# Ordering of the expert overflow (spill) path against the token-path residual and the next layer's gpsimd preloads

A Trainium2 kernel in raw Bass, reviewed for correctness before it was run.

## The reference

~~~python
import jax, jax.numpy as jnp
from jax import lax
import numpy as np
D_MODEL = 1024
BATCH = 1
SEQ = 128
DEPTH = 4
DEC_BATCH = 1
DEC_SEQ = 256
PAST_LEN = 128
GRID_W = 64
N_MIXERS = 3
N_POOL_LAYERS = (DEPTH + 2) // 3
N_MLSTM_LAYERS = (DEPTH + 1) // 3
N_MLA_LAYERS = DEPTH // 3
NORM_EPS = 1e-6
POOL_WINDOWS = (2, 4, 8, 16)
POOL_GROUPS = 4
POOL_GW = D_MODEL // POOL_GROUPS
MLSTM_HEADS = 4
MLSTM_DV = D_MODEL // MLSTM_HEADS
MLSTM_DK = MLSTM_DV // 2
MLSTM_CHUNK = 64
MLSTM_IN = 2 * MLSTM_HEADS * MLSTM_DK + 2 * MLSTM_HEADS * MLSTM_DV + 4 * MLSTM_HEADS
MLA_HEADS = 8
MLA_NOPE = 128
MLA_ROPE = 64
MLA_V = 128
MLA_Q_LORA = 512
MLA_KV_LORA = 256
MLA_IN = MLA_Q_LORA + MLA_KV_LORA + MLA_ROPE
ATTN_SCALE = (MLA_NOPE + MLA_ROPE) ** -0.5
ROPE_BASE = 10000.0
Q_BLOCK = 128
N_EXPERTS = 16
N_EXPERT_GROUPS = 4
EXPERTS_PER_GROUP = N_EXPERTS // N_EXPERT_GROUPS
TOP_K = 2
D_EXPERT = 256
kernel_name = "hybrid_pool_mlstm_mla_moe_diffusion_step"
def rmsnorm(x, g):
    xf = x.astype(jnp.float32)
    y = xf * lax.rsqrt(jnp.mean(xf * xf, axis=-1, keepdims=True) + NORM_EPS)
    return (y * g.astype(jnp.float32)).astype(x.dtype)
def ada_mod(cvec, w, b):
    m = jax.nn.silu(cvec) @ w + b
    return m.reshape(cvec.shape[0], 6, D_MODEL)
def modulate(h, shift, scale):
    return h * (1.0 + scale[:, None, :]) + shift[:, None, :]
def pool_mixer(h, w_pool, scale):
    B, N, D = h.shape
    hf = h.astype(jnp.float32)
    cs = jnp.pad(jnp.cumsum(hf, axis=1), ((0, 0), (1, 0), (0, 0)))
    t = jnp.arange(N)
    outs = []
    for g, w in enumerate(POOL_WINDOWS):
        lo = jnp.clip(t - w // 2, 0, N)
        hi = jnp.clip(t + w // 2, 0, N)
        cg = cs[:, :, g * POOL_GW:(g + 1) * POOL_GW]
        mean = (cg[:, hi] - cg[:, lo]) / (hi - lo).astype(jnp.float32)[None, :, None]
        outs.append(mean - hf[..., g * POOL_GW:(g + 1) * POOL_GW])
    pooled = jnp.stack(outs, axis=2).astype(h.dtype)
    y = jnp.einsum("bngc,gcd->bngd", pooled, w_pool).reshape(B, N, D)
    return y * scale
def mlstm_zero_state(b):
    return (jnp.zeros((b, MLSTM_HEADS, MLSTM_DK, MLSTM_DV), jnp.float32),
            jnp.zeros((b, MLSTM_HEADS, MLSTM_DK), jnp.float32),
            jnp.zeros((b, MLSTM_HEADS), jnp.float32))
def mlstm_chunkwise(q, k, v, i_raw, f_raw, state):
    C0, n0, m0 = (s.astype(jnp.float32) for s in state)
    B, H, N, _ = q.shape
    L = MLSTM_CHUNK
    nc = N // L
    def chunks(a):
        return jnp.moveaxis(a.reshape(a.shape[:2] + (nc, L) + a.shape[3:]), 2, 0)
    inputs = (chunks(q.astype(jnp.float32)), chunks(k.astype(jnp.float32)),
              chunks(v.astype(jnp.float32)), chunks(i_raw.astype(jnp.float32)),
              chunks(jax.nn.log_sigmoid(f_raw.astype(jnp.float32))))
    tri = jnp.tril(jnp.ones((L, L), dtype=bool))
    def step(carry, inp):
        C, n, m = carry
        qc, kc, vc, ic, lfc = inp
        b = jnp.cumsum(lfc, axis=-1)
        logD = jnp.where(tri, b[..., :, None] - b[..., None, :] + ic[..., None, :], -jnp.inf)
        log_state = b + m[..., None]
        m_t = jnp.maximum(log_state, jnp.max(logD, axis=-1))
        Dw = jnp.exp(logD - m_t[..., None])
        sw = jnp.exp(log_state - m_t)
        A = jnp.einsum("bhtd,bhsd->bhts", qc, kc) * Dw
        num = sw[..., None] * jnp.einsum("bhtd,bhde->bhte", qc, C) + jnp.einsum("bhts,bhse->bhte", A, vc)
        den = sw * jnp.einsum("bhtd,bhd->bht", qc, n) + jnp.sum(A, axis=-1)
        h = num / jnp.maximum(jnp.abs(den), jnp.exp(-m_t))[..., None]
        bL = b[..., -1]
        log_k = bL[..., None] - b + ic
        m_new = jnp.maximum(bL + m, jnp.max(log_k, axis=-1))
        kw = jnp.exp(log_k - m_new[..., None])
        decay = jnp.exp(bL + m - m_new)
        C_new = decay[..., None, None] * C + jnp.einsum("bhs,bhsd,bhse->bhde", kw, kc, vc)
        n_new = decay[..., None] * n + jnp.einsum("bhs,bhsd->bhd", kw, kc)
        return (C_new, n_new, m_new), h
    (C, n, m), hs = lax.scan(step, (C0, n0, m0), inputs)
    h = jnp.moveaxis(hs, 0, 2).reshape(B, H, N, MLSTM_DV)
    return h, (C, n, m)
def mlstm_mixer(h, w_in, b_gate, head_g, w_out, init_f, init_b):
    B, N, _ = h.shape
    hk, hv = MLSTM_HEADS * MLSTM_DK, MLSTM_HEADS * MLSTM_DV
    proj = h @ w_in
    def heads(a, d):
        return a.reshape(B, N, MLSTM_HEADS, d).transpose(0, 2, 1, 3)
    q = heads(proj[..., :hk], MLSTM_DK) * (MLSTM_DK ** -0.5)
    k = heads(proj[..., hk:2 * hk], MLSTM_DK)
    v = heads(proj[..., 2 * hk:2 * hk + hv], MLSTM_DV)
    o = proj[..., 2 * hk + hv:2 * hk + 2 * hv]
    g = (proj[..., 2 * hk + 2 * hv:].reshape(B, N, 4, MLSTM_HEADS) + b_gate).transpose(2, 0, 3, 1)
    h_f, st_f = mlstm_chunkwise(q, k, v, g[0], g[1], init_f)
    fl = lambda a: jnp.flip(a, axis=2)
    h_b, st_b = mlstm_chunkwise(fl(q), fl(k), fl(v), fl(g[2]), fl(g[3]), init_b)
    hs = h_f + fl(h_b)
    hs = hs * lax.rsqrt(jnp.mean(hs * hs, axis=-1, keepdims=True) + NORM_EPS)
    hs = hs.transpose(0, 2, 1, 3).reshape(B, N, hv) * head_g.astype(jnp.float32)
    y = (jax.nn.sigmoid(o.astype(jnp.float32)) * hs).astype(h.dtype) @ w_out
    return y, st_f, st_b
def rope_1d(x, pos):
    d = x.shape[-1]
    half = d // 2
    freq = jnp.power(ROPE_BASE, -jnp.arange(half, dtype=jnp.float32) / half)
    ang = pos.astype(jnp.float32)[:, None] * freq[None, :]
    shape = (x.shape[1],) + (1,) * (x.ndim - 3) + (d,)
    cos = jnp.concatenate([jnp.cos(ang), jnp.cos(ang)], -1).reshape(shape).astype(x.dtype)
    sin = jnp.concatenate([jnp.sin(ang), jnp.sin(ang)], -1).reshape(shape).astype(x.dtype)
    rot = jnp.concatenate([-x[..., half:], x[..., :half]], -1)
    return x * cos + rot * sin
def rope_axial(x, n):
    rows = n // GRID_W
    row = jnp.repeat(jnp.arange(rows), GRID_W)
    col = jnp.tile(jnp.arange(GRID_W), rows)
    r = MLA_ROPE // 2
    return jnp.concatenate([rope_1d(x[..., :r], row), rope_1d(x[..., r:], col)], -1)
def mla_project(h, w_in, q_g, kv_g, w_qb):
    B, N, _ = h.shape
    proj = h @ w_in
    q_lat = proj[..., :MLA_Q_LORA]
    ckv = rmsnorm(proj[..., MLA_Q_LORA:MLA_Q_LORA + MLA_KV_LORA], kv_g)
    kpe = proj[..., MLA_Q_LORA + MLA_KV_LORA:]
    q = (rmsnorm(q_lat, q_g) @ w_qb).reshape(B, N, MLA_HEADS, MLA_NOPE + MLA_ROPE)
    return q[..., :MLA_NOPE], q[..., MLA_NOPE:], ckv, kpe
def mla_expand(ckv, w_kvb):
    B, N, _ = ckv.shape
    kv = (ckv @ w_kvb).reshape(B, N, MLA_HEADS, MLA_NOPE + MLA_V)
    return kv[..., :MLA_NOPE], kv[..., MLA_NOPE:]
def block_attention(qn, qp, kn, kp, v):
    B, Nq, H, _ = qn.shape
    nb = Nq // Q_BLOCK
    qn_b = qn.reshape(B, nb, Q_BLOCK, H, MLA_NOPE).swapaxes(0, 1)
    qp_b = qp.reshape(B, nb, Q_BLOCK, H, MLA_ROPE).swapaxes(0, 1)
    def one(args):
        qnb, qpb = args
        s = (jnp.einsum("bqhd,bkhd->bhqk", qnb, kn) + jnp.einsum("bqhr,bkr->bhqk", qpb, kp))
        p = jax.nn.softmax(s.astype(jnp.float32) * ATTN_SCALE, axis=-1).astype(v.dtype)
        return jnp.einsum("bhqk,bkhd->bqhd", p, v)
    o = lax.map(one, (qn_b, qp_b))
    return o.swapaxes(0, 1).reshape(B, Nq, H * MLA_V)
def moe(h, w_router, b_router, wg, wu, wd):
    B, N, D = h.shape
    x = h.reshape(B * N, D)
    T = x.shape[0]
    scores = jax.nn.sigmoid((x @ w_router).astype(jnp.float32))
    sel = scores + b_router.astype(jnp.float32)
    gsc = jnp.sum(lax.top_k(sel.reshape(T, N_EXPERT_GROUPS, EXPERTS_PER_GROUP), 2)[0], axis=-1)
    best = jnp.argmax(gsc, axis=-1)
    in_group = (jnp.arange(N_EXPERTS) // EXPERTS_PER_GROUP)[None, :] == best[:, None]
    _, idx = lax.top_k(jnp.where(in_group, sel, -jnp.inf), TOP_K)
    w = jnp.take_along_axis(scores, idx, axis=-1)
    w = w / jnp.sum(w, axis=-1, keepdims=True)
    combine = jnp.sum(jax.nn.one_hot(idx, N_EXPERTS, dtype=jnp.float32) * w[..., None], axis=1)
    hid = jax.nn.silu(jnp.einsum("td,edf->tef", x, wg)) * jnp.einsum("td,edf->tef", x, wu)
    hid = hid * combine[..., None].astype(hid.dtype)
    y = jnp.einsum("tef,efd->td", hid, wd)
    return y.reshape(B, N, D)
def setup_inputs(seed: int = 0) -> dict:
    key = jax.random.key(seed)
    ks = jax.random.split(key, 32)
    f32 = jnp.float32
    def nrm(k, shape, scale):
        return jax.random.normal(k, shape, f32) * scale
    D = D_MODEL
    H = MLSTM_HEADS
    gate_off = jnp.array([0.0, 3.0, 0.0, 3.0], f32)[None, :, None]
    return {
        "x_prompt": nrm(ks[0], (BATCH, SEQ, D), 1.0),
        "x_sample": nrm(ks[1], (DEC_BATCH, DEC_SEQ, D), 1.0),
        "state_mlstm_C": nrm(ks[2], (DEC_BATCH, N_MLSTM_LAYERS, 2, H, MLSTM_DK, MLSTM_DV), 0.5),
        "state_mlstm_n": nrm(ks[3], (DEC_BATCH, N_MLSTM_LAYERS, 2, H, MLSTM_DK), 0.5),
        "state_mlstm_m": nrm(ks[4], (DEC_BATCH, N_MLSTM_LAYERS, 2, H), 0.5),
        "cache_mla_ckv": nrm(ks[5], (DEC_BATCH, N_MLA_LAYERS, PAST_LEN, MLA_KV_LORA), 1.0),
        "cache_mla_kpe": nrm(ks[6], (DEC_BATCH, N_MLA_LAYERS, PAST_LEN, MLA_ROPE), 1.0),
        "c": nrm(ks[7], (DEC_BATCH, D), 1.0),
        "c_ctx": nrm(ks[8], (D,), 1.0),
        "w_ada": nrm(ks[9], (DEPTH, D, 6 * D), 0.5 * D ** -0.5),
        "b_ada": nrm(ks[10], (DEPTH, 6 * D), 0.02),
        "norm_mix": 1.0 + nrm(ks[11], (DEPTH, D), 0.05),
        "norm_ffn": 1.0 + nrm(ks[12], (DEPTH, D), 0.05),
        "norm_final": 1.0 + nrm(ks[13], (D,), 0.05),
        "w_pool": nrm(ks[14], (N_POOL_LAYERS, POOL_GROUPS, POOL_GW, POOL_GW), POOL_GW ** -0.5),
        "pool_scale": 1.0 + nrm(ks[15], (N_POOL_LAYERS, D), 0.1),
        "w_mlstm_in": nrm(ks[16], (N_MLSTM_LAYERS, D, MLSTM_IN), D ** -0.5),
        "b_mlstm_gate": gate_off + nrm(ks[17], (N_MLSTM_LAYERS, 4, H), 0.1),
        "mlstm_head_g": 1.0 + nrm(ks[18], (N_MLSTM_LAYERS, H * MLSTM_DV), 0.05),
        "w_mlstm_out": nrm(ks[19], (N_MLSTM_LAYERS, H * MLSTM_DV, D), (H * MLSTM_DV) ** -0.5),
        "w_mla_in": nrm(ks[20], (N_MLA_LAYERS, D, MLA_IN), D ** -0.5),
        "mla_q_g": 1.0 + nrm(ks[21], (N_MLA_LAYERS, MLA_Q_LORA), 0.05),
        "mla_kv_g": 1.0 + nrm(ks[22], (N_MLA_LAYERS, MLA_KV_LORA), 0.05),
        "w_mla_qb": nrm(ks[23], (N_MLA_LAYERS, MLA_Q_LORA, MLA_HEADS * (MLA_NOPE + MLA_ROPE)), MLA_Q_LORA ** -0.5),
        "w_mla_kvb": nrm(ks[24], (N_MLA_LAYERS, MLA_KV_LORA, MLA_HEADS * (MLA_NOPE + MLA_V)), MLA_KV_LORA ** -0.5),
        "w_mla_out": nrm(ks[25], (N_MLA_LAYERS, MLA_HEADS * MLA_V, D), (MLA_HEADS * MLA_V) ** -0.5),
        "w_router": nrm(ks[26], (D, N_EXPERTS), D ** -0.5),
        "b_router": nrm(ks[27], (N_EXPERTS,), 0.01),
        "w_exp_gate": nrm(ks[28], (DEPTH, N_EXPERTS, D, D_EXPERT), D ** -0.5),
        "w_exp_up": nrm(ks[29], (DEPTH, N_EXPERTS, D, D_EXPERT), D ** -0.5),
        "w_exp_down": nrm(ks[30], (DEPTH, N_EXPERTS, D_EXPERT, D), D_EXPERT ** -0.5),
    }
def reference(x_prompt, x_sample, state_mlstm_C, state_mlstm_n, state_mlstm_m, cache_mla_ckv,
              cache_mla_kpe, c, c_ctx, w_ada, b_ada, norm_mix, norm_ffn, norm_final, w_pool,
              pool_scale, w_mlstm_in, b_mlstm_gate, mlstm_head_g, w_mlstm_out, w_mla_in, mla_q_g,
              mla_kv_g, w_mla_qb, w_mla_kvb, w_mla_out, w_router, b_router, w_exp_gate, w_exp_up,
              w_exp_down):
    x = x_prompt
    new_C, new_n, new_m, new_ckv, new_kpe = [], [], [], [], []
    for i in range(DEPTH):
        kind, j = i % N_MIXERS, i // N_MIXERS
        mod = ada_mod(c_ctx[None, :], w_ada[i], b_ada[i])
        h = modulate(rmsnorm(x, norm_mix[i]), mod[:, 0], mod[:, 1])
        if kind == 0:
            y = pool_mixer(h, w_pool[j], pool_scale[j])
        elif kind == 1:
            z = mlstm_zero_state(x.shape[0])
            y, st_f, st_b = mlstm_mixer(h, w_mlstm_in[j], b_mlstm_gate[j], mlstm_head_g[j],
                                        w_mlstm_out[j], z, z)
            new_C.append(jnp.stack([st_f[0], st_b[0]], axis=1))
            new_n.append(jnp.stack([st_f[1], st_b[1]], axis=1))
            new_m.append(jnp.stack([st_f[2], st_b[2]], axis=1))
        else:
            qn, qp, ckv, kpe = mla_project(h, w_mla_in[j], mla_q_g[j], mla_kv_g[j], w_mla_qb[j])
            kn, v = mla_expand(ckv, w_mla_kvb[j])
            y = block_attention(qn, qp, kn, kpe, v) @ w_mla_out[j]
            new_ckv.append(ckv)
            new_kpe.append(kpe)
        x = x + mod[:, None, 2] * y
        h = modulate(rmsnorm(x, norm_ffn[i]), mod[:, 3], mod[:, 4])
        x = x + mod[:, None, 5] * moe(h, w_router, b_router, w_exp_gate[i], w_exp_up[i], w_exp_down[i])
    y_prompt = rmsnorm(x, norm_final)
    new_state_mlstm_C = jnp.stack(new_C, axis=1)
    new_state_mlstm_n = jnp.stack(new_n, axis=1)
    new_state_mlstm_m = jnp.stack(new_m, axis=1)
    new_cache_mla_ckv = jnp.stack(new_ckv, axis=1)
    new_cache_mla_kpe = jnp.stack(new_kpe, axis=1)
    x = x_sample
    n_lat = x_sample.shape[1]
    for i in range(DEPTH):
        kind, j = i % N_MIXERS, i // N_MIXERS
        mod = ada_mod(c, w_ada[i], b_ada[i])
        h = modulate(rmsnorm(x, norm_mix[i]), mod[:, 0], mod[:, 1])
        if kind == 0:
            y = pool_mixer(h, w_pool[j], pool_scale[j])
        elif kind == 1:
            init_f = (state_mlstm_C[:, j, 0], state_mlstm_n[:, j, 0], state_mlstm_m[:, j, 0])
            init_b = (state_mlstm_C[:, j, 1], state_mlstm_n[:, j, 1], state_mlstm_m[:, j, 1])
            y, _, _ = mlstm_mixer(h, w_mlstm_in[j], b_mlstm_gate[j], mlstm_head_g[j],
                                  w_mlstm_out[j], init_f, init_b)
        else:
            qn, qp, ckv, kpe = mla_project(h, w_mla_in[j], mla_q_g[j], mla_kv_g[j], w_mla_qb[j])
            qp = rope_axial(qp, n_lat)
            kpe = rope_axial(kpe, n_lat)
            ckv_all = jnp.concatenate([cache_mla_ckv[:, j].astype(ckv.dtype), ckv], axis=1)
            kpe_all = jnp.concatenate([cache_mla_kpe[:, j].astype(kpe.dtype), kpe], axis=1)
            kn, v = mla_expand(ckv_all, w_mla_kvb[j])
            y = block_attention(qn, qp, kn, kpe_all, v) @ w_mla_out[j]
        x = x + mod[:, None, 2] * y
        h = modulate(rmsnorm(x, norm_ffn[i]), mod[:, 3], mod[:, 4])
        x = x + mod[:, None, 5] * moe(h, w_router, b_router, w_exp_gate[i], w_exp_up[i], w_exp_down[i])
    y_sample = rmsnorm(x, norm_final)
    return (y_prompt, y_sample, new_state_mlstm_C, new_state_mlstm_n, new_state_mlstm_m,
            new_cache_mla_ckv, new_cache_mla_kpe)
_drawn_inputs = setup_inputs
def setup_inputs(seed=0):
    import zlib
    import numpy as np
    out = dict(_drawn_inputs(seed))
    spreads = {}
    factors = {'state_mlstm_C': 2.676,
     'state_mlstm_n': 8.0,
     'state_mlstm_m': 3.853,
     'cache_mla_kpe': 3.232,
     'mla_q_g': 8.0}
    for name, (base, spread) in spreads.items():
        noise = np.random.default_rng([zlib.crc32(name.encode()), seed]).standard_normal(out[name].shape)
        drawn = base * np.exp(spread * noise) if base else spread * noise
        out[name] = __import__('jax').numpy.asarray(drawn.astype(out[name].dtype))
    for name, factor in factors.items():
        out[name] = (out[name] * factor).astype(out[name].dtype)
    return out
~~~

## The kernel before

This version failed with a data race:

~~~text
PsumBankConflict: PSUM bank conflict (core 0): DVE READ(bank4) and the earlier PE WRITE(bank4) both use PSUM bank 4, partitions 0-31, and nothing orders them: the earlier instruction is PE instruction #1391 and engine DVE is only synchronized with PE instructions through #1384. Two engines may not access one 2048-byte PSUM bank within the same 32-partition quadrant at the same time, reads included and whether or not their bytes overlap (here partitions 0-15 on PE and 0-127 on DVE): the bank is one single-ported RAM per partition and the hardware does not arbitrate. On trn2 the NEFF runs to completion and NRT reports TRAINIUM_NC_ERROR_TYPE_PSUM_COLLISION (NRT_EXEC_COMPLETED_WITH_ERR, code 1004), a colliding read can return corrupted data and a colliding Activation or DVE write is mostly dropped; measured for every pairing of a PE write, an Activation read or write and a DVE read or write in one block, clean across quadrants and across banks. Order the two with a semaphore wait, or put them on different banks. (neuron-cc's scheduler fences such pairs, in a pass concourse does not run; Tile serializes the accesses to each PSUM bank.)
Prior Instruction I-2202 :  PE Matmult out=[dt.float32@bank4_set+256:[[512, 16], [1, 128]]] in=[dt.float32@sb_ident_set:[[128, 128], [1, 128]], dt.float32@sb_arena_set+11696:[[15296, 128], [1, 16]]] start_tensor_calc=True stop_tensor_calc=True is_transpose=True tile_size=(128, 32) tile_position=(0, 0)  update:S[f_combT]++1
[cut]
~~~

Parts that the change does not touch are left out, as marked.

~~~python
from contextlib import ExitStack
import numpy as np
import concourse.bass as bass
from concourse import mybir
F32 = mybir.dt.float32
U32 = mybir.dt.uint32
ALU = mybir.AluOpType
ACT = mybir.ActivationFunctionType
AX = mybir.AxisListType
P = 128
D = 1024
KC = D // P
CTX, LAT = 128, 256
TOK = CTX + LAT
NT = TOK // P
SPAN = [(0, CTX), (CTX, TOK)]
LAYERS = 4
EPS = 1e-6
WINDOWS = (2, 4, 8, 16)
PAD = 8
HP = PAD + CTX + PAD + LAT + PAD
HP_AT = [PAD, PAD + CTX + PAD]
MH, DK, DV = 4, 128, 256
AH, NOPE, ROPE, VD = 8, 128, 64, 128
QL, KVL = 512, 256
PAST = 128
KEYS = CTX + PAST + LAT
SCALE = float((NOPE + ROPE) ** -0.5)
GRID_W = 64
NE, FE = 16, 256
UNROLL = 4
SLOTS = P
CAP = 60
NOWHERE = 5000.0
UNIT = 2048
RING = 3 * UNROLL
def constants():
# ... lines 38 to 50 left out
    ang = np.concatenate([np.tile(p[None, :].astype(np.float32) * freq[:, None], (2, 1)) for p in pos])
    trig = np.stack([np.tile(np.cos(ang), (2, 1)), np.tile(np.sin(ang), (2, 1))], 1).astype(np.float32)
# ... lines 53 to 64 left out
def build(nc, A, O, Xg, Yg):
    ctx = ExitStack()
    with ctx:
        def sb(name, shape):
            return ctx.enter_context(nc.sbuf_tensor("sb_" + name, shape, F32))
        def sem(name):
            return ctx.enter_context(nc.semaphore(name))
        ps = [ctx.enter_context(nc.psum_tensor(f"bank{i}", [P, 512], F32)) for i in range(8)]
# ... lines 73 to 98 left out
        slots = ctx.enter_context(nc.sbuf_tensor("sb_slots", [P, 2 * NT], U32))
        spill = ctx.enter_context(nc.sbuf_tensor("sb_spill", [P, 1], U32))
# ... lines 101 to 122 left out
        VX = DV + 1
# ... lines 124 to 183 left out
        pool_set = sem("pool_set"); vec_t = sem("vec_t"); vec_cols = sem("vec_cols")
        xt_full = sem("xt_full"); x_ready = sem("x_ready"); cond_ready = sem("cond_ready")
        slot_in = [sem(f"slot_in{i}") for i in range(RING)]
        ada_full = sem("ada_full"); mod_ready = sem("mod_ready"); ada_unit = sem("ada_unit")
# ... lines 188 to 220 left out
        f_w = sem("f_w"); f_gu = sem("f_gu"); f_cb = sem("f_cb"); f_sg = sem("f_sg"); f_hid = sem("f_hid")
        f_y = sem("f_y"); f_yused = sem("f_yused"); f_zero = sem("f_zero"); f_step = sem("f_step"); f_free = sem("f_free"); spill_done = sem("spill_done")
        yt_full = sem("yt_full"); yt_ready = sem("yt_ready"); out_y = sem("out_y")
        NCONST = 12
# ... lines 225 to 234 left out
        ADA_AT = [(0, 8), (8, 10), (10, 16), (16, 24)]
# ... lines 236 to 278 left out
        TURNS = (NE - 2) // UNROLL
# ... lines 280 to 314 left out
        def _(pe):
# ... lines 316 to 341 left out
            def project(r, src, ready, n_src):
                for i in range(4):
                    w = take().rearrange("p (k n) -> p k n", k=KC)
                    for b in range(2):
                        c = 2 * i + b
                        if c >= 4:
                            pe.wait_ge(x_ready, 8 * (r + 1) + c - 3)
                        for k in range(KC):
                            if c == 0:
# ... lines 351 to 353 left out
            def pool_mixer(r):
                w = take().rearrange("p (k n) -> p k n", k=KC)
                for c in range(KC):
                    g = c // 2
                    pe.wait_ge(pooled, 4 * (0 if r == 0 else 1) + g + 1)
                    if c >= 4:
                        pe.wait_ge(x_ready, 8 * (r + 1) + c - 3)
                    for k in range(2):
                        ins = mm(ps[c % 4][:, 0:TOK], w[:, 2 * g + k, (c % 2) * P:(c % 2 + 1) * P],
# ... lines 363 to 551 left out
                pe.wait_ge(rope_ready, 5)
                def scores(h, t):
                    c = NT * h + t
                    if c >= 3:
                        pe.wait_ge(e_ready, c - 2)
                    lo, hi = (0, CTX) if t == 0 else (CTX, KEYS)
                    b = ps[c % 3][:, 0:hi - lo]
                    o = (h % 2) * ROPE
                    mm(b, qnT[:, h, t * P:(t + 1) * P], knT[:, h, lo:hi], True, False)
                    mm(b, qpT[o:o + ROPE, h // 2, t * P:(t + 1) * P], kpT[o:o + ROPE, lo:hi], False, True)\
                        .then_inc(sc_full, 1)
                for t in range(NT):
                    scores(0, t)
                for h in range(AH):
                    for t in range(NT):
                        c = NT * h + t
                        pe.wait_ge(p_ready, c + 1)
                        if h and t == 0:
                            pe.wait_ge(pt_ready, 2 * h)
                        if t == 0:
                            ins = pe.transpose(ps[4][:, 256:384], pr[:, c % 2, 0:P], ident[:, :])
                        else:
                            for s in range(3):
                                bank, o = (ps[3], s * 256) if s < 2 else (ps[4], 0)
                                ins = pe.transpose(bank[:, o + (t - 1) * P:o + t * P], pr[:, c % 2, s * P:(s + 1) * P], ident[:, :])
                        ins.then_inc(pt_full, 1)
                        if h + 1 < AH:
                            scores(h + 1, t)
                    pe.wait_ge(pt_ready, 2 * (h + 1))
                    if h >= 2:
                        pe.wait_ge(oT_ready, h - 1)
                    b = ps[5 + h % 2]
                    mm(b[:, 0:CTX], vt[:, 0, h, :], prT[:, 768:896], True, True)
                    for s in range(3):
                        ins = mm(b[:, CTX:TOK], vt[:, 1 + s, h, :], prT[:, s * 256:(s + 1) * 256], s == 0, s == 2)
                    ins.then_inc(o_att, 1)
                pe.wait_ge(oT_ready, 8)
                project(r, hT, oT_ready, [8] * KC)
            def experts(L, n):
                pe.wait_ge(h_ready, 16 * (n + 1))
                for t in range(NT):
                    for k in range(KC):
                        ins = mm(ps[6][:, t * NE:(t + 1) * NE], hT[:, k, t * P:(t + 1) * P], w_rt[:, k, :], k == 0, k == KC - 1)
                ins.then_inc(rt_full, 1)
                for c in range(2 * NT):
                    for k in range(4):
                        ins = pe.transpose(ps[c][:, k * P:(k + 1) * P],
                                           hT[:, 4 * (c % 2) + k, (c // 2) * P:(c // 2 + 1) * P], ident[:, :])
                    ins.then_inc(ht_full, 1)
                if L + 1 < LAYERS:
                    ada(L + 1, *ADA_AT[1])
                pe.wait_ge(mask_ready, L + 1)
                pick = rt[:, 5, :]
                for t in range(NT + 1):
                    for q in range(min(t, NT - 1) + 1):
                        ins = mm(ps[6][:, 64 + t * NE:64 + (t + 1) * NE], tri[:, :] if q == t else ones[:, :],
                                 pick[:, q * NE:(q + 1) * NE], q == 0, q == min(t, NT - 1))
                ins.then_inc(pos_full, 1)
                if L + 1 < LAYERS:
                    ada(L + 1, *ADA_AT[2])
                u0 = moe_first[L]
                assert state["u"] == u0
                def turn_tokens(G, par):
                    pe.wait_ge(xg_in[par], G("in"))
                    for c in range(2):
                        for k in range(4):
                            ins = pe.transpose(ps[2 + c][:, k * P:(k + 1) * P], xg[:, par, (4 * c + k) * P:(4 * c + k + 1) * P],
                                               ident[:, :])
                        ins.then_inc(xt_full2, 1)
                def weights(u, it):
                    value = 16 * (u // RING + 1)
                    pe.wait_ge(slot_in[u % RING], value if it is None else it * 16 + value)
                    return slot(u)
                def gate_up(u, it, G, par):
                    pe.wait_ge(xa_ready, G + 1)
                    pe.wait_ge(xb_ready, G + 1)
                    for half in range(2):
                        w = weights(u + half, it).rearrange("p (k n) -> p k n", k=KC)
                        for k in range(KC):
                            ins = mm(ps[par][:, half * FE:(half + 1) * FE], xgT[:, par, k, :], w[:, k, :], k == 0, k == KC - 1)
                        ins.then_inc(gu_full, 1)
                def down(u, it, G, par):
                    pe.wait_ge(hid_ready, G + 1)
                    for f in range(2):
                        ins = pe.transpose(ps[4][:, f * P:(f + 1) * P], hid[:, par, f * P:(f + 1) * P], ident[:, :])
                    ins.then_inc(hidT_full, 1)
                    w = weights(u, it).rearrange("p (k n) -> p k n", k=2)
                    pe.wait_ge(hidT_ready, G + 1)
                    pe.wait_ge(yb_ready, G + 1)
                    for half in range(2):
                        for f in range(2):
                            ins = mm(ps[5 + half][:, :], hidT[:, f, :], w[:, f, half * 512:(half + 1) * 512], f == 0, f == 1)
                        ins.then_inc(yp_full, 1)
                def tokens_of(e, it):
                    v0 = 16 * ((NE * L + e) // 2 + 1)
                    turn_tokens(lambda _: v0 if it is None else it * (16 * UNROLL // 2) + v0, e % 2)
                def step(e, it):
                    G = NE * L + e if it is None else it * UNROLL + (NE * L + e)
                    gate_up(u0 + 2 + 3 * (e - 1), it, G, e % 2)
                    if e + 1 < NE:
                        tokens_of(e + 1, it)
                    down(u0 + 4 + 3 * (e - 1), it, G - 1, (e - 1) % 2)
                tokens_of(0, None)
                gate_up(u0, None, NE * L, 0)
                tokens_of(1, None)
                with pe.Fori(0, TURNS) as it:
                    for e in range(1, 1 + UNROLL):
                        step(e, it)
                for e in range(1 + TURNS * UNROLL, NE):
                    step(e, None)
                down(u0 + 3 * NE - 1, None, NE * L + NE - 1, 1)
                state["u"] = u0 + 3 * NE
                if L + 1 < LAYERS:
                    ada(L + 1, *ADA_AT[3])
                for t in range(NT):
                    pe.wait_ge(ys_ready, NT * L + t + 1)
                    for c in range(2):
                        for k in range(4):
                            ins = pe.transpose(ps[2 * t + c][:, k * P:(k + 1) * P], yg[:, t, 0, (4 * c + k) * P:(4 * c + k + 1) * P],
                                               ident[:, :])
                        ins.then_inc(yc_full, 1)
                pe.wait_ge(slots_ready, L + 1)
                over = pe.value_load(spill[0:1, 0:1], min_val=0, max_val=1)
                with pe.If(over > 0):
                    pe.wait_ge(f_comb, L + 1)
                    for t in range(NT):
                        ins = pe.transpose(ps[4][0:NE, t * P:(t + 1) * P], rt[:, 11, t * NE:(t + 1) * NE], ident[:, :])
                    ins.then_inc(f_combT, 1)
                    pe.wait_ge(f_rows, 16 * (L + 1))
                    pe.wait_ge(f_zero, L + 1)
                    with pe.Fori(0, NE) as it:
                        G = it + NE * L
                        for half in range(2):
                            pe.wait_ge(f_w, G * 48 + 16 * (half + 1))
                            w = wF.rearrange("p (k n) -> p k n", k=KC)
                            for f in range(2):
                                for k in range(KC):
                                    ins = mm(ps[2 * half + f][:, 0:TOK], w[:, k, f * P:(f + 1) * P], hT[:, k, :], k == 0, k == KC - 1)
                                ins.then_inc(f_gu, 1)
                        mm(ps[4][:, 0:TOK], ones[0:1, :], comb_row[0:1, bass.ds(it, 1), :].rearrange("p e t -> p (e t)"),
                           True, True).then_inc(f_cb, 1)
                        pe.wait_ge(f_w, G * 48 + 48)
                        pe.wait_ge(f_hid, G * 2 + 2)
                        w = wF.rearrange("p (k n) -> p k n", k=2)
                        for c in range(KC):
                            if c >= 2:
                                pe.wait_ge(f_yused, G * 8 + (c - 1))
                            for f in range(2):
                                ins = mm(ps[5 + c % 2][:, 0:TOK], w[:, f, c * P:(c + 1) * P], hidF[:, f, :], f == 0, f == 1)
                            ins.then_inc(f_y, 1)
                with pe.Else():
                    pe.sem_inc(f_combT, 1)
                    pe.sem_inc(f_gu, 4 * NE)
                    pe.sem_inc(f_cb, NE)
                    pe.sem_inc(f_y, 8 * NE)
            pe.wait_ge(const_in, 16 * NCONST)
            pe.wait_ge(rows_loaded, 160)
            pe.wait_ge(pool_set, 3)
            pe.transpose(ps[6][:, 0:124], rows_in[0:124, 0, :], ident[0:124, 0:124])
            pe.transpose(ps[6][:, 128:224], rows_in[0:96, 1, :], ident[0:96, 0:96])
            pe.transpose(ps[6][:, 256:352], rows_in[0:96, 2, :], ident[0:96, 0:96]).then_inc(vec_t, 1)
            pe.wait_ge(x_loaded, 16 * NT)
            for c in range(KC):
                if c >= 4:
                    pe.wait_ge(x_ready, c - 3)
                for t in range(NT):
                    ins = pe.transpose(ps[c % 4][:, t * P:(t + 1) * P], x_in[:, t, c * P:(c + 1) * P], ident[:, :])
                ins.then_inc(xt_full, 1)
            pe.wait_ge(vec_cols, 3)
            ada(0, 0, 24)
            for L in range(LAYERS):
                norm(2 * L)
                if L + 1 < LAYERS:
                    ada(L + 1, *ADA_AT[0])
                (pool_mixer, mlstm, mla)[L % 3](2 * L)
                norm(2 * L + 1)
                experts(L, 2 * L + 1)
            norm(2 * LAYERS)
            for t in range(NT):
                for half in range(2):
                    c = 2 * t + half
                    pe.wait_ge(h_scaled, 16 * (2 * LAYERS + 1))
                    if c >= 4:
                        pe.wait_ge(yt_ready, c - 3)
                    for k in range(4):
                        ins = pe.transpose(ps[c % 4][:, k * P:(k + 1) * P], hT[:, 4 * half + k, t * P:(t + 1) * P], ident[:, :])
                    ins.then_inc(yt_full, 1)
        @block.scalar
        def _(act):
            n_step = {"n": 0}
            def step(ins):
                ins.then_inc(act_step, 1)
                n_step["n"] += 1
            def settle():
                act.wait_ge(act_step, n_step["n"])
            act.dma_start(ident[:, :], A["k_ident"]).then_inc(const_in, 16)
            act.dma_start(rows_in[0:8, 0, :], A["c_ctx"].rearrange("(r n) -> r n", n=P)).then_inc(rows_loaded, 16)
            act.dma_start(rows_in[8:16, 0, :], A["c"].rearrange("a (r n) -> (a r) n", n=P)).then_inc(rows_loaded, 16)
            act.dma_start(rows_in[16:48, 0, :], A["norm_mix"].rearrange("l (r n) -> (l r) n", n=P)).then_inc(rows_loaded, 16)
            act.dma_start(rows_in[48:80, 0, :], A["norm_ffn"].rearrange("l (r n) -> (l r) n", n=P)).then_inc(rows_loaded, 16)
            act.dma_start(rows_in[80:88, 0, :], A["norm_final"].rearrange("(r n) -> r n", n=P)).then_inc(rows_loaded, 16)
            act.dma_start(rows_in[88:104, 0, :], A["pool_scale"].rearrange("l (r n) -> (l r) n", n=P)).then_inc(rows_loaded, 16)
            act.dma_start(rows_in[104:112, 0, :], A["mlstm_head_g"].rearrange("l (r n) -> (l r) n", n=P)).then_inc(rows_loaded, 16)
            act.dma_start(rows_in[112:116, 0, :], A["mla_q_g"].rearrange("l (r n) -> (l r) n", n=P)).then_inc(rows_loaded, 16)
            act.dma_start(rows_in[116:124, 0, :], A["state_mlstm_n"].rearrange("b l s h k -> (b l s h) k")).then_inc(rows_loaded, 16)
            act.dma_start(rows_in[0:96, 1:3, :],
                          A["b_ada"].rearrange("l (r n) -> (l r) n", n=P).rearrange("(a r) n -> r a n", a=2)).then_inc(rows_loaded, 16)
            for t in range(NT):
                src = A["x_prompt"][0] if t == 0 else A["x_sample"][0, (t - 1) * P:t * P]
                act.dma_start(x_in[:, t, :], src).then_inc(x_loaded, 16)
            act.dma_start(trig[:, :, :], A["k_trig"]).then_inc(const_in, 16)
            act.dma_start(rot[:, :], A["k_rot"]).then_inc(const_in, 16)
            act.dma_start(tri[:, :], A["k_tri"]).then_inc(const_in, 16)
            act.dma_start(base[:, :], A["k_base"].partition_broadcast(P)).then_inc(const_in, 16)
            act.dma_start(w_rt[:, :, :], A["w_router"].rearrange("(k p) n -> p k n", p=P)).then_inc(const_in, 16)
            act.dma_start(w_gt[:, :, :], A["w_mlstm_in"][0, :, 3072:3088].rearrange("(k p) n -> p k n", p=P)).then_inc(const_in, 16)
            act.dma_start(w_kp[:, :, :], A["w_mla_in"][0, :, 768:832].rearrange("(k p) n -> p k n", p=P)).then_inc(const_in, 16)
            act.dma_start(b_rt[:, :], A["b_router"].partition_broadcast(P)).then_inc(const_in, 16)
            act.dma_start(b_gt[:, :], A["b_mlstm_gate"].rearrange("l a h -> (l a h)").partition_broadcast(P)).then_inc(const_in, 16)
            act.dma_start(g_kv[:, :], A["mla_kv_g"][0].partition_broadcast(P)).then_inc(const_in, 16)
            with nc.allow_non_contiguous_dma(reason="eight floats"):
                act.dma_start(m0[:, :], A["state_mlstm_m"].rearrange("b l s h -> h (b l s)")).then_inc(const_in, 16)
            act.wait_ge(vec_cols, 1)
            cc = vecs[:, 0:16].rearrange("p (c k) -> p k c", c=2)
            act.wait_ge(const_in, 16 * NCONST)
            act.activation(cond[:, :, :], cc, ACT.Exp, scale=-1.0).then_inc(cond_ready, 1)
            def norm(n, bias, out):
                if n and n % 2 == 0:
                    act.wait_ge(spill_done, n // 2)
                for k in range(4):
                    act.wait_ge(x_ready, 8 * (n + 1) - 6 + 2 * k)
                    if n:
                        act.wait_ge(ms_full, n)
                    act.activation(sq[:, 2 * k:2 * k + 2, :], xT[:, 2 * k:2 * k + 2, :], ACT.Square).then_inc(sq_ready, 1)
                act.wait_ge(ms_full, n + 1)
                if n:
                    act.wait_ge(h_scaled, 16 * n)
                step(act.activation(rstd[:, :], ps[6][:, 0:TOK], ACT.Ln, bias=eps[:, 0:1]))
                settle()
                act.activation(rstd[:, :], rstd[:, :], ACT.Exp, scale=-0.5).then_inc(rstd_ready, 1)
                if bias is None:
                    return
                for k in range(KC):
                    for c in range(2):
                        act.wait_ge(h_scaled, 16 * n + 2 * k + c + 1)
                        o = out(k, c)
                        act.activation(o, hT[:, k, SPAN[c][0]:SPAN[c][1]], ACT.Identity, bias=bias[:, k, c:c + 1]).then_inc(h_ready, 1)
            def h_out(k, c):
                return hT[:, k, SPAN[c][0]:SPAN[c][1]]
            def hp_out(k, c):
                return hp[:, k, HP_AT[c]:HP_AT[c] + SPAN[c][1] - SPAN[c][0]]
# ... lines 803 to 912 left out
            def experts(L, n):
# ... lines 914 to 930 left out
                def step(e, it):
                    G = NE * L + e if it is None else it * UNROLL + (NE * L + e)
# ... lines 933 to 951 left out
                with act.If(over > 0):
                    with act.Fori(0, NE) as it:
                        G = it + NE * L
# ... lines 955 to 981 left out
        def _(v):
# ... lines 983 to 993 left out
            for c in range(KC):
                v.wait_ge(xt_full, c + 1)
                v.tensor_copy(xT[:, c, :], ps[c % 4][:, 0:TOK]).then_inc(x_ready, 1)
            v.wait_ge(vec_cols, 3)
            v.wait_ge(cond_ready, 1)
# ... lines 999 to 1025 left out
            def residual(r, gate, src, wait):
                for c in range(KC):
                    if wait is not None:
                        v.wait_ge(y_full, wait + c + 1)
                    for q in range(2):
                        a, b = SPAN[q]
                        ins = v.scalar_tensor_tensor(out=xT[:, c, a:b], in0=src(c)[:, a:b], scalar=gate[:, c, q:q + 1],
                                                     in1=xT[:, c, a:b], op0=ALU.mult, op1=ALU.add)
                    ins.then_inc(x_ready, 1)
            def pool_mixer(r):
                v.wait_ge(h_ready, 16 * (r + 1))
# ... lines 1037 to 1237 left out
            def experts(L, n):
# ... lines 1239 to 1315 left out
                def one(e, it):
                    G = NE * L + e if it is None else it * UNROLL + (NE * L + e)
# ... lines 1318 to 1337 left out
                for t in range(NT):
                    a, b = t * P, (t + 1) * P
                    for c in range(KC):
                        v.wait_ge(yc_full, 2 * NT * L + 2 * t + c // 4 + 1)
                        ins = v.scalar_tensor_tensor(out=xT[:, c, a:b], in0=ps[2 * t + c // 4][:, (c % 4) * P:(c % 4 + 1) * P],
                                                     scalar=gate[:, c, min(t, 1):min(t, 1) + 1], in1=xT[:, c, a:b],
                                                     op0=ALU.mult, op1=ALU.add)
                        if t == NT - 1:
                            ins.then_inc(x_ready, 1)
                if L + 1 < LAYERS:
                    modulation(L + 1)
                over = v.value_load(spill[0:1, 0:1], min_val=0, max_val=1)
                with v.If(over > 0):
                    v.wait_ge(x_ready, 8 * (n + 2))
                    v.wait_ge(f_combT, L + 1)
                    v.tensor_copy(combT[0:NE, :], ps[4][0:NE, 0:TOK]).then_inc(f_combT_ready, 1)
                    v.memset(yacc[:, :, :], 0.0).then_inc(f_zero, 1)
                    v.wait_ge(f_zero, L + 1)
                    with v.Fori(0, NE) as it:
                        G = it + NE * L
                        for f in range(2):
                            v.wait_ge(f_sg, G * 2 + (f + 1))
                            v.wait_ge(f_gu, G * 4 + (3 + f))
                            v.wait_ge(f_cb, G + 1)
                            v.tensor_tensor(sg[:, f, :], sg[:, f, :], ps[2 + f][:, 0:TOK], ALU.mult).then_inc(f_step, 1)
                            v.wait_ge(f_step, G * 2 + (f + 1))
                            v.tensor_tensor(hidF[:, f, :], sg[:, f, :], ps[4][:, 0:TOK], ALU.mult).then_inc(f_hid, 1)
                        for c in range(KC):
                            v.wait_ge(f_y, G * 8 + (c + 1))
                            v.tensor_tensor(yacc[:, c, :], yacc[:, c, :], ps[5 + c % 2][:, 0:TOK], ALU.add).then_inc(f_yused, 1)
                    v.wait_ge(f_yused, 8 * NE * (L + 1))
                    for c in range(KC):
                        for q in range(2):
                            a, b = SPAN[q]
                            ins = v.scalar_tensor_tensor(out=xT[:, c, a:b], in0=yacc[:, c, a:b], scalar=gate[:, c, q:q + 1],
                                                         in1=xT[:, c, a:b], op0=ALU.mult, op1=ALU.add)
                    ins.then_inc(spill_done, 1)
                with v.Else():
                    v.sem_inc(f_combT_ready, 1)
                    v.sem_inc(f_zero, 1)
                    v.sem_inc(f_step, 2 * NE)
                    v.sem_inc(f_hid, 2 * NE)
                    v.sem_inc(f_yused, 8 * NE)
                    v.sem_inc(spill_done, 1)
            modulation(0)
            for L in range(LAYERS):
                kind = L % 3
                norm(2 * L, amp[:, 0, :, :])
                if kind == 0:
                    pool_mixer(2 * L)
                elif kind == 1:
                    mlstm(2 * L)
                else:
                    mla(2 * L)
                residual(2 * L, gpool if kind == 0 else mod[:, L, 16:24, :], lambda c: ps[c % 4], 8 * L)
                norm(2 * L + 1, amp[:, 1, :, :])
                experts(L, 2 * L + 1)
            norm(2 * LAYERS, vecs[:, 80:88])
        @block.gpsimd
        def _(g):
            g.memset(ones[:, :], 1.0).then_inc(pool_set, 1)
            g.memset(mean_ones[:, :], 1.0 / D).then_inc(pool_set, 1)
            g.memset(eps[:, :], EPS).then_inc(pool_set, 1)
            def pooling_tables(n):
                for a, b in ((0, PAD), (PAD + CTX, 2 * PAD + CTX), (HP - PAD, HP)):
                    g.memset(hp[:, :, a:b], 0.0).then_inc(pads_set, 1)
                g.dma_start(inv[:, :, :], A["k_inv"].partition_broadcast(P)).then_inc(inv_in, 16)
            g.wait_ge(vec_t, 1)
            g.wait_ge(xt_full, KC)
            pooling_tables(0)
            g.memset(zeros, 0.0).then_inc(zeros_set, 1)
            g.wait_ge(zeros_set, 1)
            for e in range(NE):
                g.dma_start(Xg[e * SLOTS:(e + 1) * SLOTS, :], zeros).then_inc(zeroed if e > 1 else y_stored[e], 16)
            g.wait_ge(zeroed, 16 * (NE - 2))
            for i in range(2):
                g.wait_ge(y_stored[i], 16)
            def at_slot(j):
                return bass.IndirectOffsetOnAxis(ap=slots[:, j:j + 1], axis=0)
            def experts(L):
                g.wait_ge(slots_ready, L + 1)
                for t in range(NT):
                    g.wait_ge(ht_ready, 2 * NT * L + 2 * t + 2)
                    for q in range(2):
                        g.indirect_dma_start(out=Xg, out_offset=at_slot(q * NT + t), in_=htok[:, t, :], in_offset=None,
                                             bounds_check=NE * SLOTS - 1, oob_is_err=False).then_inc(scattered, 16)
                g.wait_ge(scattered, 16 * 2 * NT * (L + 1))
                for par in range(2):
                    g.dma_start(xg[:, par, :], Xg[par * SLOTS:(par + 1) * SLOTS, :]).then_inc(xg_in[par], 16)
                def store(G, rows, par):
                    g.wait_ge(ya_ready, G + 1)
                    g.wait_ge(yb_ready, G + 2)
                    g.wait_ge(slots_ready, L + 1)
                    g.dma_start(Yg[rows, :], ysb[:, par, :]).then_inc(y_stored[par], 16)
                with g.Fori(0, NE // 2 - 1) as it:
                    for par in range(2):
                        g.wait_ge(xt_full2, it * 4 + (2 * (NE * L + par) + 2))
                        g.sem_inc(f_free, 1)
                        g.dma_start(xg[:, par, :], Xg[bass.ds(it * (2 * SLOTS) + (2 + par) * SLOTS, SLOTS), :]).then_inc(xg_in[par], 16)
                        store(it * 2 + (NE * L + par), bass.ds(it * (2 * SLOTS) + par * SLOTS, SLOTS), par)
                for par in range(2):
                    e = NE - 2 + par
                    store(NE * L + e, slice(e * SLOTS, (e + 1) * SLOTS), par)
                for par in range(2):
                    g.wait_ge(y_stored[par], 16 * (NE // 2 * (L + 1) + 1))
                for t in range(NT):
                    for q in range(2):
                        g.indirect_dma_start(out=yg[:, t, q, :], out_offset=None, in_=Yg, in_offset=at_slot(q * NT + t),
                                             bounds_check=NE * SLOTS - 1, oob_is_err=False).then_inc(yg_in[t], 16)
                over = g.value_load(spill[0:1, 0:1], min_val=0, max_val=1)
                with g.If(over > 0):
                    g.wait_ge(f_combT_ready, L + 1)
                    g.dma_start(comb_row[0:1, :, :], combT[0:NE, :]).then_inc(f_rows, 16)
                    g.wait_ge(f_rows, 16 * (L + 1))
                    with g.Fori(0, NE) as it:
                        for n, (name, k) in enumerate((("w_exp_gate", KC), ("w_exp_up", KC), ("w_exp_down", 2))):
                            if n:
                                g.wait_ge(f_gu, it * 4 + (4 * NE * L + 2 * n))
                                g.sem_inc(f_free, 1)
                            g.dma_start(wF.rearrange("p (k n) -> p k n", k=k),
                                        A[name][L, bass.ds(it, 1)].rearrange("e (k p) n -> p (e k) n", p=P)).then_inc(f_w, 16)
                            g.wait_ge(f_w, it * 48 + (48 * NE * L + 16 * (n + 1)))
                        g.wait_ge(f_y, it * 8 + (8 * NE * L + 8))
                with g.Else():
                    g.sem_inc(f_rows, 16)
                    g.sem_inc(f_w, 48 * NE)
            experts(0)
            g.wait_ge(x_ready, 24)
            g.memset(vx[:, :, :, DV:VX], 1.0).then_inc(vx_ones, 1)
            g.dma_start(mask[:, :, :], A["k_mask"]).then_inc(tables_in, 16)
            g.dma_start(sel, A["k_sel"]).then_inc(tables_in, 16)
            for d in range(2):
                g.dma_start(cx[:, d, :, 0:DV], A["state_mlstm_C"][0, 0, d].rearrange("h k v -> k h v")).then_inc(state_in, 16)
            with nc.allow_non_contiguous_dma(reason="eight floats"):
                g.wait_ge(rows_done, 1)
                g.dma_start(O["new_m"][0, 0, 0].rearrange("(h o) -> h o", o=1), rE[:, 0, CTX - 1:CTX]).then_inc(out_m, 16)
                g.dma_start(O["new_m"][0, 0, 1].rearrange("(h o) -> h o", o=1), rE[:, 1, 0:1]).then_inc(out_m, 16)
            for h in range(MH):
                for d in range(2):
                    g.wait_ge(c_copied, 2 * h + d + 1)
                    g.dma_start(O["new_C"][0, 0, d, h], c_st).then_inc(out_c, 16)
            g.wait_ge(n_copied, 1)
            g.dma_start(O["new_n"].rearrange("b l d h k -> (b l d h) k"), n_t[0:8, :]).then_inc(out_n, 16)
            g.wait_ge(out_m, 32)
            g.wait_ge(out_c, 16 * 8)
            g.wait_ge(out_n, 16)
            experts(1)
            g.wait_ge(pl_full, 12)
            g.dma_start(cache, A["cache_mla_ckv"][0, 0]).then_inc(cache_in, 16)
            for half in range(2):
                g.dma_start(kp2[:, 1, half * ROPE:(half + 1) * ROPE], A["cache_mla_kpe"][0, 0]).then_inc(cache_in, 16)
            g.wait_ge(pl_ready, 12)
            g.dma_start(O["new_kpe"][0, 0], pl[:, 0, QL + KVL:]).then_inc(out_kv, 16)
            g.wait_ge(pn_ready, 4)
            g.dma_start(O["new_ckv"][0, 0], pl[:, 0, QL:QL + KVL]).then_inc(out_kv, 16)
            g.wait_ge(out_kv, 32)
            experts(2)
            g.wait_ge(x_ready, 56)
            pooling_tables(1)
            g.wait_ge(inv_in, 32)
            experts(3)
INPUTS = ["x_prompt", "x_sample", "state_mlstm_C", "state_mlstm_n", "state_mlstm_m", "cache_mla_ckv", "cache_mla_kpe",
          "c", "c_ctx", "w_ada", "b_ada", "norm_mix", "norm_ffn", "norm_final", "w_pool", "pool_scale", "w_mlstm_in",
          "b_mlstm_gate", "mlstm_head_g", "w_mlstm_out", "w_mla_in", "mla_q_g", "mla_kv_g", "w_mla_qb", "w_mla_kvb",
          "w_mla_out", "w_router", "b_router", "w_exp_gate", "w_exp_up", "w_exp_down"]
OUTPUTS = [("y_prompt", (1, CTX, D)), ("y_sample", (1, LAT, D)), ("new_C", (1, 1, 2, MH, DK, DV)),
           ("new_n", (1, 1, 2, MH, DK)), ("new_m", (1, 1, 2, MH)), ("new_ckv", (1, 1, CTX, KVL)),
           ("new_kpe", (1, 1, CTX, ROPE))]
def kernel(**inputs):
    import concourse.bacc as bacc
    from concourse.bass_utils import run_bass_kernel_spmd
    nc = bacc.Bacc("TRN2", target_bir_lowering=False, num_devices=1)
    arrays = {name: np.ascontiguousarray(inputs[name]) for name in INPUTS}
    arrays.update(constants())
    A = {name: nc.dram_tensor("in_" + name, a.shape, mybir.dt.from_np(a.dtype), kind="ExternalInput").ap()
         for name, a in arrays.items()}
    O = {name: nc.dram_tensor("out_" + name, shape, F32, kind="ExternalOutput").ap() for name, shape in OUTPUTS}
    Xg = nc.dram_tensor("slot_in", (NE * SLOTS, D), F32).ap()
    Yg = nc.dram_tensor("slot_out", (NE * SLOTS, D), F32).ap()
    build(nc, A, O, Xg, Yg)
    r = run_bass_kernel_spmd(nc, [{"in_" + k: a for k, a in arrays.items()}], core_ids=[0])
    return tuple(r.results[0]["out_" + name] for name, _ in OUTPUTS)
~~~

## The change

When an expert receives more tokens than its cap, a dense fallback recomputes the overflowing contributions and adds them to the residual. The change makes PE hold its first overflow transposes until the vector engine has drained the ordinary residual out of PSUM. It also makes gpsimd wait for the fallback to finish before it writes the next mixer's tables into shared SBUF. Branch structure, arithmetic and the semaphore increments stay as they were.

~~~diff
--- before.py
+++ after.py
@@ -673,8 +673,9 @@
                 pe.wait_ge(slots_ready, L + 1)
                 over = pe.value_load(spill[0:1, 0:1], min_val=0, max_val=1)
                 with pe.If(over > 0):
                     pe.wait_ge(f_comb, L + 1)
+                    pe.wait_ge(x_ready, 8 * (n + 2))
                     for t in range(NT):
                         ins = pe.transpose(ps[4][0:NE, t * P:(t + 1) * P], rt[:, 11, t * NE:(t + 1) * NE], ident[:, :])
                     ins.then_inc(f_combT, 1)
                     pe.wait_ge(f_rows, 16 * (L + 1))
@@ -1462,8 +1463,9 @@
                     g.sem_inc(f_rows, 16)
                     g.sem_inc(f_w, 48 * NE)
             experts(0)
             g.wait_ge(x_ready, 24)
+            g.wait_ge(spill_done, 1)
             g.memset(vx[:, :, :, DV:VX], 1.0).then_inc(vx_ones, 1)
             g.dma_start(mask[:, :, :], A["k_mask"]).then_inc(tables_in, 16)
             g.dma_start(sel, A["k_sel"]).then_inc(tables_in, 16)
             for d in range(2):
@@ -1492,8 +1494,9 @@
             g.dma_start(O["new_ckv"][0, 0], pl[:, 0, QL:QL + KVL]).then_inc(out_kv, 16)
             g.wait_ge(out_kv, 32)
             experts(2)
             g.wait_ge(x_ready, 56)
+            g.wait_ge(spill_done, 3)
             pooling_tables(1)
             g.wait_ge(inv_in, 32)
             experts(3)
 INPUTS = ["x_prompt", "x_sample", "state_mlstm_C", "state_mlstm_n", "state_mlstm_m", "cache_mla_ckv", "cache_mla_kpe",
~~~

## The check

The check is the build for the chip, then a run in the instruction-level simulator with its race detector on. The run must end, and the outputs must be finite and agree with the reference within bounds. The ways it can end:

A. it passes
B. a data race: two accesses to the same memory (SBUF, PSUM or DRAM) that nothing orders, a PSUM bank conflict among them
C. a semaphore race: a wait that different increments can meet, or an increment or clear that is not ordered with a wait and can change what the wait sees
D. deadlock or hang: instructions wait on each other for ever, whether the build finds the cycle, the simulator stops, or the run times out
E. NaN or inf turns up in an output or on the way
F. wrong values: finite, but they differ from the reference by more than the check allows
G. a read of memory that was never written or still holds another tile's data, or an access out of bounds
H. the build refuses the kernel: no space, an operand or instruction that the hardware rules do not allow, or a check of the builder such as low-precision accumulation
I. the chip stops the program with an error

## The review, before the run

**Reported conflict.** The vector residual for `t = 2` reads `ps[2 * t + c // 4]`, which is banks 4 and 5. The overflow branch then transposes `rt[:, 11, ...]` into `ps[4][0:NE, ...]`. The Trainium skill's PSUM page forbids two engines on one bank and quadrant at once, whatever the bytes. The new line is `pe.wait_ge(x_ready, 8 * (n + 2))`.

Count: 8 increments come from the initial load, 8 from each mixer residual, and 8 from each expert residual (only at `t == NT - 1`). After experts of layer L the total is 8(2L+3). With n = 2L+1 this equals 8(n+2), so the wait is met only by the last bank 5 read. No later `x_ready` increment can come before PE moves on.

**Deadlock from the new PE wait.** The residual needs `yc_full`, which PE raises before the branch. `modulation(L+1)` needs the `ada` work that PE issued even earlier. No cycle.

**New gpsimd waits.** `spill_done` rises once per layer in both branches, on the vector engine only. Value 1 follows layer 0 and value 3 follows layer 2, which matches the two waits.
- Gpsimd finishes its own overflow loop inside `experts(L)` before it waits.
- The vector engine needs nothing from gpsimd after that loop, so these waits cannot cycle.
- After layer 1 no such wait is needed. `pl_full` 12 comes from PE work behind `norm(4)`, whose scalar part waits `spill_done` 2.
- The final norm has n = 8 and waits for 4.

**Banks inside the overflow loop.**
- Bank 4 at trip 0: the `combT` copy precedes `f_combT_ready`, then the DMA, then `f_rows`, on which PE waits.
- Bank 4 at later trips, and banks 0–3: PE passed `f_hid` at G·2+2, which follows the vector reads of `ps[2+f]` and `ps[4]`. It also follows `f_sg`, provided the hidden scalar code raises `f_sg` after its last read of `ps[f]`.
- Banks 5 and 6: c ≥ 2 waits `f_yused` G·8+c−1. For c = 0 and 1 of the next trip, `f_hid` comes after the preceding `yacc` adds in vector order.
- After the loop, the next norm's writes to bank 6 wait for `sq_ready`, and the scalar engine reaches that only after `spill_done`.

**SBUF inside the loop.**
- `wF` is reloaded only after `f_gu` +2, `f_gu` +4 and `f_y` +8. Each load is waited to completion, so the 16-step `f_w` counts cannot mix.
- `hidF` and `sg` are rewritten only behind the next trip's `f_gu`, which is after PE's `down` matmuls.
- `yacc` read-modify-write across trips is ordered by the `f_step` self-wait.
- `xT` is updated after `x_ready` and after `f_yused` 8·NE·(L+1).

**Semaphore totals.** The visible Else branches add what the taken path adds: `f_gu` 64, `f_cb` 16, `f_y` 128, `f_w` 768, `f_rows` 16, `f_hid` 32, `f_step` 32, `f_yused` 128. `f_free` differs between branches, but no visible line waits on it.

**The `spill` flag.** The vector engine rewrites it in the next layer. Gpsimd's load of the old value is ordered before that by `vx_ones`, `cache_in` or the pooling tables.

**Shapes.** Gate and up use `w[:, k, f*P:(f+1)*P]` against `hT[:, k, :]`, N = 384, within one bank. The broadcast matmul has K = 1. `wF` holds 2048 floats in both views. The change adds only waits, and the earlier version already built.

**Least trust.** The scalar engine's overflow body and the code that fills `rt[:, 11, :]` are not shown. The gather is the other weak place: rows at index `NOWHERE` are skipped with `oob_is_err=False`, so `yg` keeps old contents there. A zero weight does not cancel a NaN. The earlier run executed layer 0's gather and combine and reported only the bank conflict, which is mild evidence that those rows are finite. Later trips of the overflow loop may not have run under the detector in this form.

Chances: A 0.62, B 0.15, C 0.04, D 0.04, E 0.03, F 0.08, G 0.02, H 0.01, I 0.01.

Forecast: A.

## The result

The version passed the check.

## Why

**Bank 4 at the entry to the overflow path.** The earlier run decides this place. Its report names a PE transpose into bank 4 at offset 256 on 16 partitions, with `f_combT` raised. Only the last transpose of `for t in range(NT)` carries that increment, so it is t = 2. If the count covers matmul-type instructions only, the three `rt[:, 11, ...]` transposes are #1389 to #1391, and the four `yc_full` transposes before them (t = 2, c = 1) are #1385 to #1388. #1384 is then the last transpose of t = 2, c = 0. That transpose raises `yc_full` to the value DVE waits for before it reads `ps[2 * t + c // 4]` with t = 2 and c < 4, which is bank 4. The numbers fit: DVE was draining bank 4 while PE had run past it.

Now PE executes `pe.wait_ge(x_ready, 8 * (n + 2))` first. In the lines shown, `x_ready` rises 8 times for the initial copy, 8 per mixer residual and 8 per expert residual. After layer L that is 8(2L+3), and n = 2L+1 makes the wait the same number: 24, 40, 56, 72. It is met only by the eighth instruction of the t = 2 pass, after every read of banks 4 and 5.

- With `8 * (n + 1)` the wait would already hold from the mixer residual, and the reported conflict would return.
- With `8 * (n + 3)` PE would stop in the branch, before the next mixer in code order. The missing eight increments come from that mixer's residual, which needs PE results, so neither engine could go on.

**Bank 4 inside the overflow path.** DVE's `combT` copy raises `f_combT_ready`. Gpsimd waits for it, starts the `comb_row` DMA, and PE waits for `f_rows` before the first broadcast matmul. On later trips PE has passed `pe.wait_ge(f_hid, G * 2 + 2)`, which follows both DVE reads of `ps[4]`.

**Banks 0 to 3, 5 and 6.** On the first trip the new wait covers the residual's reads of banks 0 to 5. `f_zero` is a second guard, because DVE raises it after the residual. From c = 2 on in each trip, `f_yused` at `G * 8 + (c - 1)` releases the bank, 5 or 6, used two chunks before; banks 0 to 3 and chunks 0 and 1 of later trips lie behind `f_hid`, for banks 0 and 1 provided the scalar lines left out raise `f_sg` after their last read.

**The gpsimd preloads.** `x_ready` 24 and 56 are reached at the end of the ordinary residual, before DVE's overflow branch. Gpsimd's own last wait in the branch is for `f_y`, while DVE may still have to add `yacc` into `xT`. `spill_done` is raised after that addition, once per layer in either branch, so values 1 and 3 mean that layers 0 and 2 have finished. Had the first wait been for 2, gpsimd would have stood before the `vx` memset in code order, and DVE's second increment comes after layer 1's mixer, which needs those preloads. Layer 1 needs no such line if `pl_full` 12 is raised, in lines left out, by layer 2's projections: these lie behind `norm(4)`, whose scalar part waits for `spill_done` 2.

**Not settled.** No run shows the new version without either gpsimd wait, so whether each was needed is not run. Which SBUF ranges overlap depends on the arena layout, in lines left out. The earlier report shows that the overflow branch was entered, but does not name the layer. The scalar body of the overflow path is also among the lines left out.

## On a chip

The Trainium skill's PSUM page says that the hardware neither arbitrates nor stalls on a shared bank, so on a chip the safety of bank 4 in the overflow path rests on the `x_ready` and `f_` waits; the pass speaks for the paths this input took. The ScalarE page measures `exp` on trn2 off by up to 165 ULP, and nothing shown says whether the simulator reproduces that, so closeness to the reference on a chip is open. No chip run is shown.

## The review in hindsight

The review was right, and the deciding step was the count: 8(2L+3) increments after layer L, equal to `8 * (n + 2)` with n = 2L+1, "met only by the last bank 5 read". That closed the reported conflict with a number. It then checked, for each new wait, which increment meets it and whether the engine that raises it can still get there, and it found why layer 1 needs no third `spill_done` wait.

One gap was small. The bank list treats banks 0–3 and 5 through `f_hid` and `f_yused`, as reuse inside the loop. On the first trip the nearest earlier reads of banks 0 to 3 and 5 in the lines shown are the residual's, and the first line that orders them is the new `x_ready` wait. The conclusion holds, but that step was left implicit.

The caution about `f_sg` and `rt[:, 11, :]` was fair, since those lines are left out. The doubt about `NOWHERE` rows in the gather did not come true in this run; the code shown does not say why.

## What to carry to other kernels

When a rare branch reuses a PSUM bank, list the last access to that bank by each other engine on the ordinary path, reads and writes alike, and for each find a wait before the reuse that cannot be met until that access has completed. Count the semaphore from the start of the kernel: one group too few can bring the race back, and one group too many can ask for work that lies behind the waiter. When a branch ends on one engine later than on another, make every engine that reuses the branch's memory wait for a signal that follows the last use by every other engine, and raise that signal in both arms of the branch or after it.
